# Ordering of the Pool engine's half-partition score sums and full-width output gating in the last head of phase 1

A Trainium2 kernel in raw Bass, reviewed for correctness before it was run.

## The reference

~~~python
import jax, jax.numpy as jnp
from jax import lax
import numpy as np
D_MODEL = 1024
BATCH = 1
SEQ = 128
DEPTH = 1
DEC_BATCH = 1
DEC_SEQ = 1024
PAST_LEN = 256
GRID_W = 64
HEAD_DIM = 64
N_HEADS = D_MODEL // HEAD_DIM
N_KV_HEADS = N_HEADS // 4
KV_GROUP = N_HEADS // N_KV_HEADS
ROPE_THETA = 10000.0
Q_BLOCK = 128
R_DK = 128
R_HEADS = D_MODEL // R_DK
R_DV = D_MODEL // R_HEADS
CHUNK = 64
D_FF = 2816
EPS = 1e-6
ATT_W = N_HEADS * HEAD_DIM
KV_W = N_KV_HEADS * HEAD_DIM
REC_K = R_HEADS * R_DK
REC_V = R_HEADS * R_DV
IN_WIDTHS = (ATT_W, KV_W, KV_W, REC_K, REC_K, REC_K, REC_V, REC_V, D_MODEL, D_MODEL)
IN_W = sum(IN_WIDTHS)
IN_SPLITS = tuple(int(s) for s in np.cumsum(IN_WIDTHS)[:-1])
kernel_name = "hybrid_gqa_hgrn2_diffusion_step"
def rmsnorm(x, gain):
    xf = x.astype(jnp.float32)
    y = xf * lax.rsqrt(jnp.mean(xf * xf, axis=-1, keepdims=True) + EPS)
    return (y * gain.astype(jnp.float32)).astype(x.dtype)
def axial_angles(n_tokens):
    rows = n_tokens // GRID_W
    row = jnp.repeat(jnp.arange(rows, dtype=jnp.float32), GRID_W)
    col = jnp.tile(jnp.arange(GRID_W, dtype=jnp.float32), rows)
    half = HEAD_DIM // 2
    inv_freq = 1.0 / (ROPE_THETA ** (jnp.arange(0, half, 2, dtype=jnp.float32) / half))
    return row[:, None] * inv_freq, col[:, None] * inv_freq
def _rotate(xa, ang):
    x1, x2 = jnp.split(xa, 2, axis=-1)
    cos = jnp.cos(ang)[None, :, None, :]
    sin = jnp.sin(ang)[None, :, None, :]
    return jnp.concatenate([x1 * cos - x2 * sin, x1 * sin + x2 * cos], axis=-1)
def apply_axial_rope(x, ang_row, ang_col):
    xf = x.astype(jnp.float32)
    half = HEAD_DIM // 2
    return jnp.concatenate([_rotate(xf[..., :half], ang_row), _rotate(xf[..., half:], ang_col)], axis=-1).astype(x.dtype)
def block_attention(q, k, v):
    B, Lq = q.shape[0], q.shape[1]
    nb = Lq // Q_BLOCK
    qb = q.reshape(B, nb, Q_BLOCK, N_KV_HEADS, KV_GROUP, HEAD_DIM).transpose(1, 0, 2, 3, 4, 5)
    kf = k.astype(jnp.float32)
    vf = v.astype(jnp.float32)
    scale = HEAD_DIM ** -0.5
    def one_block(qblk):
        s = jnp.einsum("bqkgd,bskd->bkgqs", qblk.astype(jnp.float32), kf) * scale
        p = jax.nn.softmax(s, axis=-1)
        return jnp.einsum("bkgqs,bskd->bqkgd", p, vf)
    o = lax.map(one_block, qb)
    return o.transpose(1, 0, 2, 3, 4, 5).reshape(B, Lq, ATT_W).astype(q.dtype)
def chunk_recurrence(q, k, v, g, s0):
    B, L, H, _ = q.shape
    DV = v.shape[-1]
    nc = L // CHUNK
    def to_chunks(a):
        return a.reshape(B, nc, CHUNK, H, a.shape[-1]).transpose(1, 0, 3, 2, 4)
    causal = jnp.tril(jnp.ones((CHUNK, CHUNK), jnp.float32))
    def step(S, inp):
        qc, kc, vc, gc = inp
        b = jnp.cumsum(gc, axis=2)
        b_last = b[:, :, -1:, :]
        q_dec = qc * jnp.exp(b)
        k_dec = kc * jnp.exp(-b)
        scores = jnp.einsum("bhtk,bhsk->bhts", q_dec, k_dec) * causal
        o = jnp.einsum("bhts,bhsv->bhtv", scores, vc) + jnp.einsum("bhtk,bhkv->bhtv", q_dec, S)
        S_new = jnp.exp(b_last[:, :, 0, :])[..., None] * S + jnp.einsum("bhsk,bhsv->bhkv", kc * jnp.exp(b_last - b), vc)
        return S_new, o
    S_fin, o = lax.scan(step, s0.astype(jnp.float32), (to_chunks(q), to_chunks(k), to_chunks(v), to_chunks(g)))
    return o.transpose(1, 0, 3, 2, 4).reshape(B, L, H, DV), S_fin
def token_mixer(h, w_in, w_o, q_gain, k_gain, r_gain, lb, ang_row, ang_col, ctx_k, ctx_v, s0_fwd, s0_bwd):
    B, L, _ = h.shape
    f32 = jnp.float32
    aq, ak, av, rq, rf_fwd, rf_bwd, ri, rg, za, zr = jnp.split(h @ w_in, IN_SPLITS, axis=-1)
    q = rmsnorm(aq.reshape(B, L, N_HEADS, HEAD_DIM), q_gain)
    k = rmsnorm(ak.reshape(B, L, N_KV_HEADS, HEAD_DIM), k_gain)
    v = av.reshape(B, L, N_KV_HEADS, HEAD_DIM)
    if ctx_k is None:
        k_all, v_all = k, v
    else:
        q = apply_axial_rope(q, ang_row, ang_col)
        k = apply_axial_rope(k, ang_row, ang_col)
        k_all = jnp.concatenate([k, ctx_k.astype(k.dtype)], axis=1)
        v_all = jnp.concatenate([v, ctx_v.astype(v.dtype)], axis=1)
    attn = block_attention(q, k_all, v_all)
    rqf = jax.nn.silu(rq.astype(f32)).reshape(B, L, R_HEADS, R_DK) * (R_DK ** -0.5)
    rif = ri.astype(f32).reshape(B, L, R_HEADS, R_DV)
    def gates(zf, lb_d):
        f = lb_d + (1.0 - lb_d) * jax.nn.sigmoid(zf.astype(f32).reshape(B, L, R_HEADS, R_DK))
        return 1.0 - f, jnp.log(f)
    k_f, g_f = gates(rf_fwd, lb[0])
    k_b, g_b = gates(rf_bwd, lb[1])
    if s0_fwd is None:
        s0_fwd = jnp.zeros((B, R_HEADS, R_DK, R_DV), f32)
        s0_bwd = jnp.zeros((B, R_HEADS, R_DK, R_DV), f32)
    o_f, S_f = chunk_recurrence(rqf, k_f, rif, g_f, s0_fwd)
    o_b, S_b = chunk_recurrence(rqf[:, ::-1], k_b[:, ::-1], rif[:, ::-1], g_b[:, ::-1], s0_bwd)
    o_rec = rmsnorm(o_f + o_b[:, ::-1], r_gain) * jax.nn.silu(rg.astype(f32)).reshape(B, L, R_HEADS, R_DV)
    rec = o_rec.reshape(B, L, REC_V).astype(h.dtype)
    merged = jax.nn.sigmoid(za) * attn + jax.nn.sigmoid(zr) * rec
    return merged @ w_o, k, v, S_f, S_b
def conv_ffn(h, w_up, conv_w, conv_b, w_down):
    u = h @ w_up
    up = jnp.pad(u, ((0, 0), (1, 1), (0, 0)))
    u = up[:, :-2] * conv_w[0] + up[:, 1:-1] * conv_w[1] + up[:, 2:] * conv_w[2] + conv_b
    a, b = jnp.split(u, 2, axis=-1)
    return (jax.nn.silu(a) * b) @ w_down
def adaln(cond, w, b):
    mod = (jax.nn.silu(cond) @ w + b).reshape(cond.shape[0], 6, D_MODEL)
    return tuple(mod[:, i][:, None, :] for i in range(6))
def setup_inputs(seed: int = 0) -> dict:
    key = jax.random.key(seed)
    ks = jax.random.split(key, 24)
    d = D_MODEL
    def nrm(k, shape, s):
        return jax.random.normal(k, shape, jnp.float32) * s
    return {
        "x_prompt": nrm(ks[0], (BATCH, SEQ, d), 1.0),
        "x_sample": nrm(ks[1], (DEC_BATCH, DEC_SEQ, d), 1.0),
        "c": nrm(ks[2], (DEC_BATCH, d), 1.0),
        "cache_k": nrm(ks[3], (DEC_BATCH, DEPTH, PAST_LEN, N_KV_HEADS, HEAD_DIM), 1.0),
        "cache_v": nrm(ks[4], (DEC_BATCH, DEPTH, PAST_LEN, N_KV_HEADS, HEAD_DIM), 1.0),
        "state_hgrn": nrm(ks[5], (DEC_BATCH, DEPTH, 2, R_HEADS, R_DK, R_DV), 0.5),
        "c_ctx": nrm(ks[6], (d,), 1.0),
        "ada_w": nrm(ks[7], (DEPTH, d, 6 * d), 0.5 * d ** -0.5),
        "ada_b": nrm(ks[8], (DEPTH, 6 * d), 0.02),
        "norm1": 1.0 + nrm(ks[9], (DEPTH, d), 0.02),
        "norm2": 1.0 + nrm(ks[10], (DEPTH, d), 0.02),
        "w_in": nrm(ks[11], (DEPTH, d, IN_W), d ** -0.5),
        "q_norm": 1.0 + nrm(ks[12], (DEPTH, HEAD_DIM), 0.02),
        "k_norm": 1.0 + nrm(ks[13], (DEPTH, HEAD_DIM), 0.02),
        "hgrn_lb_logits": nrm(ks[14], (2, DEPTH + 1, REC_K), 0.1),
        "hgrn_norm": 1.0 + nrm(ks[15], (DEPTH, R_DV), 0.02),
        "w_o": nrm(ks[16], (DEPTH, d, d), d ** -0.5),
        "w_up": nrm(ks[17], (DEPTH, d, 2 * D_FF), d ** -0.5),
        "conv_w": nrm(ks[18], (DEPTH, 3, 2 * D_FF), 3 ** -0.5),
        "conv_b": nrm(ks[19], (DEPTH, 2 * D_FF), 0.02),
        "w_down": nrm(ks[20], (DEPTH, D_FF, d), D_FF ** -0.5),
        "final_norm": 1.0 + nrm(ks[21], (d,), 0.02),
    }
def reference(x_prompt, x_sample, c, cache_k, cache_v, state_hgrn, c_ctx, ada_w, ada_b, norm1, norm2,
              w_in, q_norm, k_norm, hgrn_lb_logits, hgrn_norm, w_o, w_up, conv_w, conv_b, w_down, final_norm):
    lb_all = jnp.cumsum(jax.nn.softmax(hgrn_lb_logits.astype(jnp.float32), axis=1), axis=1)
    ang_row, ang_col = axial_angles(x_sample.shape[1])
    xp, xs = x_prompt, x_sample
    new_k, new_v, new_s = [], [], []
    for l in range(DEPTH):
        lb = lb_all[:, l].reshape(2, R_HEADS, R_DK)
        sh1, sc1, g1, sh2, sc2, g2 = adaln(c_ctx[None, :], ada_w[l], ada_b[l])
        h = rmsnorm(xp, norm1[l]) * (1.0 + sc1) + sh1
        out, k_c, v_c, s_f, s_b = token_mixer(h, w_in[l], w_o[l], q_norm[l], k_norm[l], hgrn_norm[l], lb,
                                              None, None, None, None, None, None)
        xp = xp + g1 * out
        h = rmsnorm(xp, norm2[l]) * (1.0 + sc2) + sh2
        xp = xp + g2 * conv_ffn(h, w_up[l], conv_w[l], conv_b[l], w_down[l])
        new_k.append(k_c)
        new_v.append(v_c)
        new_s.append(jnp.stack([s_f, s_b], axis=1).astype(xp.dtype))
        sh1, sc1, g1, sh2, sc2, g2 = adaln(c, ada_w[l], ada_b[l])
        h = rmsnorm(xs, norm1[l]) * (1.0 + sc1) + sh1
        out, _, _, _, _ = token_mixer(h, w_in[l], w_o[l], q_norm[l], k_norm[l], hgrn_norm[l], lb,
                                      ang_row, ang_col, cache_k[:, l], cache_v[:, l],
                                      state_hgrn[:, l, 0], state_hgrn[:, l, 1])
        xs = xs + g1 * out
        h = rmsnorm(xs, norm2[l]) * (1.0 + sc2) + sh2
        xs = xs + g2 * conv_ffn(h, w_up[l], conv_w[l], conv_b[l], w_down[l])
    y_prompt = rmsnorm(xp, final_norm)
    y_sample = rmsnorm(xs, final_norm)
    new_cache_k = jnp.stack(new_k, axis=1)
    new_cache_v = jnp.stack(new_v, axis=1)
    new_state_hgrn = jnp.stack(new_s, axis=1)
    return (y_prompt, y_sample, new_cache_k, new_cache_v, new_state_hgrn)
_drawn_inputs = setup_inputs
def setup_inputs(seed=0):
    import zlib
    import numpy as np
    out = dict(_drawn_inputs(seed))
    spreads = {}
    factors = {'cache_k': 8.0,
     'cache_v': 8.0,
     'state_hgrn': 8.0,
     'norm1': 2.889,
     'norm2': 8.0,
     'q_norm': 8.0,
     'k_norm': 7.841,
     'hgrn_norm': 8.0,
     'conv_b': 8.0,
     'final_norm': 7.484}
    for name, (base, spread) in spreads.items():
        noise = np.random.default_rng([zlib.crc32(name.encode()), seed]).standard_normal(out[name].shape)
        drawn = base * np.exp(spread * noise) if base else spread * noise
        out[name] = __import__('jax').numpy.asarray(drawn.astype(out[name].dtype))
    for name, factor in factors.items():
        out[name] = (out[name] * factor).astype(out[name].dtype)
    return out
~~~

## The kernel before

This version failed with a data race:

~~~text
RaceCondition: Serialization hazard (Pool instruction with Q7 core 0 reading SBUF partitions 64-79 then Pool instruction with Q7 core 4 reading SBUF partitions 64-79): the earlier instruction is Pool instruction #120 and engine Pool is only synchronized with Pool instructions through #116 when the current instruction issues; two Q7 cores both reading, or both writing, the same 16 SBUF partitions at the same time can corrupt data and hang the Pool engine (seen on trn2 hardware). Make the Pool engine wait for the earlier instruction's completion before it issues the current one.
Earlier instruction:
I-940 :  PL TensorTensor out=[dt.float32@masked_scores_set+33088:[[512, 64], [1, 64]]] in=[dt.float32@masked_scores_set+33088:[[512, 64], [1, 64]], dt.float32@masked_scores_set+33152:[[512, 64], [1, 64]]] op=AluOpType.add  update:S[r_last_sum]++1
Current instruction:
I-942 :  PL TensorTensor wait:S[r_o_out]>=132 out=[dt.float32@rec_out_set:[[1152, 128], [1, 384]]] in=[dt.float32@rec_out_set:[[1152, 128], [1, 384]], dt.float32@rg_set:[[1152, 128], [1, 384]]] op=AluOpType.mult  update:S[r_last_gated]++1
~~~

Parts that the change does not touch are left out, as marked.

~~~python
from contextlib import ExitStack
import concourse.bass as bass
from concourse import mybir
F32 = mybir.dt.float32
F32R = mybir.dt.float32r
BF16 = mybir.dt.bfloat16
ALU = mybir.AluOpType
ACT = mybir.ActivationFunctionType
LN_EXP = "natural_log_exp_and_others"
AX_X = mybir.AxisListType.X
P = 128
D = 1024
KC = D // P
T_CTX, T_LAT = 128, 1024
T = T_CTX + T_LAT
NT = T // P
G = 384
NG = T // G
HEAD = 64
NKV, GQ = 4, 4
PAST = 256
NKC = NT + PAST // P
CH = 64
NCH = NT
RH = 8
D_FF = 2816
FB = D_FF // P
EPS = 1e-6
B_Q, B_K, B_V, B_RQ, B_RFF, B_RFB, B_RI, B_RG, B_ZA, B_ZR = 0, 8, 10, 12, 20, 28, 36, 44, 52, 60
CHAIN2 = 31
RANGES = ((0, T_CTX), (T_CTX, T))
# ... lines 32 to 43 left out
def split_groups(g):
    lo, hi = g * G, (g + 1) * G
    return [(max(lo, a), min(hi, b), n) for n, (a, b) in enumerate(RANGES) if max(lo, a) < min(hi, b)]
def build(nc, a, outs):
    y_prompt, y_sample, out_k, out_v, out_state = outs
    rec_dram = nc.dram_tensor("rec_scratch", (RH, P, T), F32, kind="Internal").ap()
    mix_dram = nc.dram_tensor("mix_scratch", (KC, P, T), F32, kind="Internal").ap()
# ... lines 51 to 55 left out
    with ExitStack() as ctx:
        def sb(name, shape, dt=F32, c=ctx):
            return c.enter_context(nc.sbuf_tensor(name, shape, dt))
        def pb(name, shape, dt=F32, c=ctx):
            return c.enter_context(nc.psum_tensor(name, shape, dt))
        sems = []
        def sem(name):
            sems.append(nc.alloc_semaphore(name))
            return sems[-1]
        HH = sb("act_hi", [P, KC, T], F32R)
        HL = sb("act_lo", [P, KC, T], F32R)
        ident = sb("ident", [P, P])
        ones = sb("ones", [P, P])
        CW = sb("conv_t", [P, 4, 2 * FB])
        MOD = sb("mod", [P, 48, 2])
# ... lines 71 to 77 left out
        W = (sb("w_raw", [P, 2, KC, P]), sb("w_hi", [P, 3, KC, P], F32R), sb("w_lo", [P, 3, KC, P], F32R))
# ... lines 79 to 81 left out
        for done in spent:
            nc.release_semaphore(done)
        PS = pb("mix_ps", [P, 8, 512])
# ... lines 85 to 87 left out
MOD_NOW, MOD_LATER = (0, 2, 1, 3, 4, 5, 6), (7, 8, 9, 10, 11)
def phase0(nc, a, sb_, pb_, sem, W, w_in, first_units, HH, HL, ident, ones, CW, MOD, A1, A2, lb, lb1, lb1n, rgain, C2, SEL):
    with ExitStack() as ctx:
        def sb(name, shape, dt=F32):
            return ctx.enter_context(nc.sbuf_tensor(name, shape, dt))
        WR, WH, WL = W
        NCOL = len(MOD_NOW)
        AHEAD = 3
        VT = sb("vec_t", [P, 112])
# ... lines 97 to 99 left out
        X = sb("x0", [P, NT, D])
        AW = sb("ada_w", [P, AHEAD, KC, 512])
        MR = sb("mod_rows", [P, 2, 512])
        HF = sb("h_f32", [P, 3, 512])
        junk = sb("junk0", [P, D])
        SIL = sb("cond_silu", [P, 2, KC])
        CS = sb("cond_silu32", [P, KC, 32])
        SG = sb("cond_sig", [P, 2 * KC])
        LD = sb("lb_diff", [P, 2 * RH])
        SS = sb("ss0", [P, NT])
        RS = sb("rs0", [P, NT])
        vps = ctx.enter_context(nc.psum_tensor("vps", [P, 512], F32))
        aps = ctx.enter_context(nc.psum_tensor("ada_ps", [P, 2, 512], F32))
        mps = ctx.enter_context(nc.psum_tensor("mod_ps", [P, 512], F32))
        xps = ctx.enter_context(nc.psum_tensor("x_ps", [P, 4, 512], F32))
# ... lines 115 to 124 left out
        GR = [(0, 1, 0), (1, 5, 1), (5, 9, 1)]
        NX = 3 * KC
        X_FOR = {3: range(0, 6), 4: range(6, 15), 5: range(15, 20), 6: range(20, NX)}
# ... lines 128 to 303 left out
                    j, (t0, t1, _) = n // 3, GR[n % 3]
                    dve.wait_ge(hi_done, n + 1)
                    nc.vector.tensor_tensor(HL[:, j, t0 * P:t1 * P], HF[:, n % 3, 0:(t1 - t0) * P],
                                            HH[:, j, t0 * P:t1 * P].bitcast(F32), ALU.subtract).then_inc(lo_done, 1)
                for n in range(NX):
                    j, (t0, t1, grp) = n // 3, GR[n % 3]
                    if n in (0, 12):
                        first_modulation(n // 12)
                    if n % 3 < 2:
                        dve.wait_ge(xt_done, n + 1)
                        if n >= 3:
                            dve.wait_ge(lo_done, n - 1)
                        nc.vector.tensor_scalar(HF[:, n % 3, 0:(t1 - t0) * P], xps[:, n % 4, 0:(t1 - t0) * P],
                                                A1[:, j, grp:grp + 1], MOD[:, j, grp:grp + 1], ALU.mult, ALU.add).then_inc(hf_done, 1)
                    if n:
                        low_part(n - 1)
                low_part(NX - 1)
                dve.wait_ge(mod_t, NCOL)
                modulation(16, 28, vps)
def three_pass(nc, out, w_hi, w_lo, x_hi, x_lo, k, last):
    nc.tensor.matmul(out, w_hi, x_hi, start=(k == 0), stop=False)
    nc.tensor.matmul(out, w_hi, x_lo, start=False, stop=False)
    return nc.tensor.matmul(out, w_lo, x_hi, start=False, stop=last)
def load_qkv(sp, WR, w_in, w_in64, kv, u, done):
    if u < 2:
        sp.dma_start(WR[:, u], w_in[kv * 2 + (B_Q + u)]).then_inc(done, 16)
    else:
        sp.dma_start(WR[:, 0, :, 0:HEAD], w_in64[kv + 2 * B_K]).then_inc(done, 16)
        sp.dma_start(WR[:, 0, :, HEAD:P], w_in64[kv + 2 * B_V]).then_inc(done, 16)
def phase1(nc, a, sem, W, w_in64, HH, HL, ident, ones, lb, lb1, lb1n, rgain, w_in, rec_dram, out_state, spent, MOD, A2, C2, SEL):
    with ExitStack() as ctx:
        def sb(name, shape, dt=F32):
            return ctx.enter_context(nc.sbuf_tensor(name, shape, dt))
        def pb(name, shape):
            return ctx.enter_context(nc.psum_tensor(name, shape, F32))
        WR, WH, WL = W
        S = sb("states", [P, 2, NCH + 1, P])
        TK = sb("keys_values_t", [P, NT, 3, P])
        QI = sb("q_state", [P, 2, T])
        QKD = sb("q_k_dec", [P, 4, T])
        QD, KD = QKD[:, 0:2], QKD[:, 2:4]
        SIG = sb("sig_f", [P, 2, T])
        RQ, RIT, RG, ZR = sb("rq", [P, T]), sb("ri_t", [P, T]), sb("rg", [P, T]), sb("zr", [P, T])
        OT = sb("rec_out", [P, T])
        GB = sb("log_f", [P, 2, T])
        BB = sb("cum_log_f", [P, T])
        AM = sb("masked_scores", [P, 2, 2 * P])
        M2 = sb("causal2", [P, P + CH])
        EL, E1, E2, L1 = sb("chunk_decay", [P, 2, NCH]), sb("first_decay", [P, 2, NCH]), sb("second_decay", [P, NCH]), sb("first_log", [P, NCH])
        MK = sb("chunk_start", [P, T], BF16)
        EPSB = sb("eps_r", [P, 1])
        SQ = KD[:, 0]
        AW = QKD[:, :, :].rearrange("p a t -> p (a t)")[:, 0:KC * 512].rearrange("p (k c) -> p k c", k=KC)
        MR = OT[:, 0:1024].rearrange("p (a c) -> p a c", a=2)
        ada = a["ada_w"][0].rearrange("(k p) (b c) -> b p k c", p=P, c=512)
        ada_in, ada_done, ada_out, mod_t = sem("r_ada_in"), sem("r_ada_done"), sem("r_ada_out"), sem("r_mod_t")
        ada_zero, mod_sum, mod_ok = sem("r_ada_zero"), sem("r_mod_sum"), sem("r_mod_ok")
        proj = pb("proj_ps", [P, 2, 512])
        tps = pb("t_o_ps", [P, 2, 512])
        kvps = pb("kv_ps", [P, 2, 512])
        aps = pb("scores_ps", [P, 2, 512])
        raw_in = [sem("r_raw_in0"), sem("r_raw_in1")]
        w_go, w_hi, w_split = sem("r_w_go"), sem("r_w_hi"), sem("r_w_split")
        proj_done, proj_out = sem("r_proj_done"), sem("r_proj_out")
        log_f, cum_f, exp_f = sem("r_log_f"), sem("r_cum_f"), sem("r_exp_f")
        dir_ready, dve_ch = sem("r_dir_ready"), sem("r_dve_chain")
        t_done, t_out, t_out_v, kv_done = sem("r_t_done"), sem("r_t_out"), sem("r_t_out_dve"), sem("r_kv_done")
        st = [sem("r_state_f"), sem("r_state_b")]
        a_done, a_out, o_done, o_out = sem("r_a_done"), sem("r_a_out"), sem("r_o_done"), sem("r_o_out")
        a_mask = sem("r_a_mask")
        ss_done, ss_out, ss_inv = sem("r_ss_done"), sem("r_ss_out"), sem("r_ss_inv")
        rec_t, rec_ready = sem("r_rec_t"), sem("r_rec_ready")
        zr_sig, gate_ok = sem("r_zr_sig"), sem("r_gate_ok")
        last_sum = sem("r_last_sum")
        last_gate, last_gated, last_inv = sem("r_last_gate"), sem("r_last_gated"), sem("r_last_inv")
        s0_in, rec_store, st_store = sem("r_s0_in"), sem("r_rec_store"), sem("r_state_store")
        m_in, mk_ok, zero_ok = sem("r_mask_in"), sem("r_mk_ok"), sem("r_zero_ok")
        UNITS = (B_RQ, B_RFF, B_RFB, B_RI, B_ZR, B_RG)
        NU = len(UNITS)
        PG = NU * NG
        U_RQ, U_RFF, U_RFB, U_RI, U_ZR, U_RG = range(NU)
        THIRDS = ((0, 3), (3, 6), (6, KC))
        C_SPLIT, C_PROJ, C_OUT = 2, 9, 2
        FWD = [(c, NCH if c == 0 else c + 1) for c in range(NCH)]
        BWD = [(c, NCH if c == 0 else c - 1) for c in reversed(range(NCH))]
        NL = NCH - 1
        def t_bank(j):
            return (tps, kvps)[j // 2 % 2][:, j % 2]
        def links(d, j):
            return j + 1 - (d == 0 and j == NT - 1) - (d == 1 and j >= NT - 2)
        with nc.Block() as block:
            @block.sync
            def _(sp):
                sp.dma_start(M2[:, :], a["c_mask"]).then_inc(m_in, 16)
                def load(h, u):
                    sp.wait_ge(w_split, h * NU + (u - 2 + 1 + C_SPLIT))
                    sp.dma_start(WR[:, u % 2], w_in[h + UNITS[u]]).then_inc(raw_in[u % 2], 16)
                def load_next_phase(u):
                    sp.wait_ge(w_split, RH * NU + (u - 2 + 1 + C_SPLIT))
                    load_qkv(sp, WR, w_in, w_in64, 0, u, raw_in[u % 2])
                def first_states(r):
                    sp.dma_start(S[:, 0, 1, :], a["state_hgrn"][0, 0, 0][r]).then_inc(s0_in, 16)
                    sp.dma_start(S[:, 1, NCH - 1, :], a["state_hgrn"][0, 0, 1][r]).then_inc(s0_in, 16)
                def store_states(r):
                    for d in range(2):
                        sp.wait_ge(st[d], r * NL + NL)
                        sp.dma_start(out_state[0, 0, d][r], S[:, d, NCH, :]).then_inc(st_store, 16)
                def store_rec(r):
                    sp.wait_ge(rec_ready, r * NG + NG + 1)
                    sp.dma_start(rec_dram[r], OT[:, :]).then_inc(rec_store, 16)
                def window(r, last):
                    if last:
                        ahead = [lambda u=u: load_next_phase(u) for u in range(3)]
                    else:
                        ahead = [lambda u=u: load(r + 2, u) for u in range(4)]
                    load(r + 1, 4)
                    load(r + 1, 5)
                    store_states(r)
                    ahead[0]()
                    sp.wait_ge(o_done, r * NT + NT + 1)
                    first_states(r + 1)
                    ahead[1]()
                    store_rec(r)
                    for go in ahead[2:]:
                        go()
                def load_chunk(i):
                    if i:
                        sp.wait_ge(ada_done, i)
                    sp.dma_start(AW, ada[MOD_LATER[i]]).then_inc(ada_in, 16)
                load_chunk(0)
                load(0, 3)
                load(0, 4)
                first_states(0)
                load_chunk(1)
                load(0, 5)
                load_chunk(2)
                load_chunk(3)
                load(1, 0)
                load_chunk(4)
                for u in range(1, 4):
                    load(1, u)
                with sp.Fori(0, RH - 2) as r:
                    window(r, False)
                window(RH - 2, True)
                store_states(RH - 1)
                for g in range(NG):
                    sp.wait_ge(rec_ready, (RH - 1) * NG + g + 2)
                    sp.dma_start(rec_dram[RH - 1][:, g * G:(g + 1) * G], OT[:, g * G:(g + 1) * G]).then_inc(rec_store, 16)
                sp.wait_ge(rec_store, 16 * (RH - 1 + NG) + 1)
                sp.wait_ge(st_store, 32 * RH + 1)
            @block.gpsimd
            def _(pool):
                pool.sem_inc(w_split, C_SPLIT + 3)
                pool.sem_inc(w_hi, 3)
                pool.sem_inc(raw_in[0], 32)
                pool.sem_inc(raw_in[1], 16)
                for done in spent:
                    pool.sem_clear(done)
                def split(u, n0, raw, used):
                    pool.wait_ge(raw_in[u % 2], raw)
                    pool.wait_ge(proj_done, used)
                    pool.sem_inc(w_go, 1)
                    nc.gpsimd.tensor_copy(WH[:, u % 3], WR[:, u % 2]).then_inc(w_hi, 1)
                    pool.wait_ge(w_hi, n0 + (u + 1))
                    nc.gpsimd.tensor_tensor(WL[:, u % 3], WR[:, u % 2], WH[:, u % 3].bitcast(F32), ALU.subtract).then_inc(w_split, 1)
                def split_unit(r, u):
                    split(u, r * NU, r * 48 + 16 * (u // 2 + 1), r * PG + (NG * (u - 3) + NG + C_PROJ))
                for u in range(3, NU):
                    split_unit(0, u)
                with pool.Fori(1, RH) as r:
                    for u in range(NU):
                        split_unit(r, u)
                for u in range(3):
                    split(u, RH * NU, RH * 48 + (16, 16, 48)[u], RH * PG + NG * (u - 3) + NG + C_PROJ)
                pool.wait_ge(zr_sig, RH)
                nc.gpsimd.tensor_tensor(RG[:, :], RG[:, :], ZR[:, :], ALU.mult).then_inc(last_gate, 1)
                pool.wait_ge(last_gate, 1)
                for j in range(NT + 1):
                    if j < NT:
                        pool.wait_ge(a_mask, (RH - 1) * NT + j + 1)
                        nc.gpsimd.tensor_tensor(AM[0:CH, j % 2, 0:CH], AM[0:CH, j % 2, 0:CH], AM[0:CH, j % 2, P:P + CH], ALU.add)
                        nc.gpsimd.tensor_tensor(AM[CH:P, j % 2, CH:P], AM[CH:P, j % 2, CH:P], AM[CH:P, j % 2, P:P + CH], ALU.add).then_inc(last_sum, 1)
                    if j in (5, 8, 9):
                        g = (j - 4) // 2
                        cols = slice(g * G, (g + 1) * G)
                        pool.wait_ge(o_out, (RH - 1) * 2 * NT + 6 * (g + 1))
                        nc.gpsimd.tensor_tensor(OT[:, cols], OT[:, cols], RG[:, cols], ALU.mult).then_inc(last_gated, 1)
            @block.tensor
            def _(pe):
                pe.sem_inc(proj_done, C_PROJ)
                pe.sem_inc(t_done, 1)
                pe.sem_inc(o_done, 1)
                def unit_part(h, u, g, part):
                    n = NG * u + g
                    k0, k1 = THIRDS[part]
                    if part == 0:
                        if g == 0:
                            pe.wait_ge(w_split, h * NU + (u + 1 + C_SPLIT))
                        pe.wait_ge(proj_out, h * PG + (n - 2 + 1 + C_OUT))
                    for k in range(k0, k1):
                        m = three_pass(nc, proj[:, n % 2, 0:G], WH[:, u % 3, k], WL[:, u % 3, k],
                                       HH[:, k, g * G:(g + 1) * G], HL[:, k, g * G:(g + 1) * G], k, k == KC - 1)
                    if k1 == KC:
                        m.then_inc(proj_done, 1)
                def unit(h, u):
                    for g in range(NG):
                        for part in range(3):
                            unit_part(h, u, g, part)
                def transposes(r, j):
                    if j == 0:
                        pe.wait_ge(dir_ready, r * 2 + 3)
                    if j % 3 == 0:
                        pe.wait_ge(proj_out, r * PG + (NG * U_RI + j // 3 + 1 + C_OUT))
                    if j >= 4:
                        if j % 2:
                            pe.wait_ge(t_out_v, r * 4 + j // 2 - 1)
                        else:
                            pe.wait_ge(t_out, r * 5 + j // 2 - 1)
                    cols = slice(j * P, (j + 1) * P)
                    nc.tensor.transpose(t_bank(j)[:, 0:P], SIG[:, 0, cols], ident[:, :])
                    nc.tensor.transpose(t_bank(j)[:, P:2 * P], SIG[:, 1, cols], ident[:, :])
                    nc.tensor.transpose(t_bank(j)[:, 2 * P:3 * P], RIT[:, cols], ident[:, :]).then_inc(t_done, 1)
                def chunk_states(r, j):
                    if j == 0:
                        pe.wait_ge(t_out, r * 5 + 5)
                        pe.wait_ge(t_out_v, r * 4 + 4)
                    if j >= 2:
                        for d in range(2):
                            pe.wait_ge(st[d], r * NL + links(d, j - 2))
                    for d, order in enumerate((FWD, BWD)):
                        c = order[j][0]
                        m = nc.tensor.matmul(kvps[:, j % 2, d * P:(d + 1) * P], TK[:, c, d, :], TK[:, c, 2, :], start=True, stop=True)
                    m.then_inc(kv_done, 1)
                def scores(r, j, last=False):
                    if j >= 2:
                        pe.wait_ge(a_mask if last else a_out, r * NT + j - 1)
                    cols = slice(j * P, (j + 1) * P)
                    for d in range(2):
                        m = nc.tensor.matmul(aps[:, (j + 1) % 2, (1 - d) * P:(2 - d) * P], KD[:, d, cols], QD[:, d, cols], start=True, stop=True)
                    m.then_inc(a_done, 1)
                def outputs(r, j, last=False):
                    if j == 0:
                        pe.wait_ge(s0_in, r * 32 + 32)
                        for s in st:
                            pe.wait_ge(s, r * NL + NL)
                    if last:
                        pe.wait_ge(last_sum, j + 1)
                    else:
                        pe.wait_ge(a_out, r * NT + j + 1)
                    if j >= 2:
                        pe.wait_ge(o_out, r * 2 * NT + 2 * (j - 1))
                    o = tps[:, j % 2, 0:P]
                    m = nc.tensor.matmul(o, TK[:, j, 2, :], AM[:, j % 2, 0:P], start=True, stop=(j == 0))
                    for d in range(2 if j else 0):
                        m = nc.tensor.matmul(o, S[:, d, j, :], QI[:, d, j * P:(j + 1) * P], start=False, stop=(d == 1))
                    m.then_inc(o_done, 1)
                def sum_squares(r, g):
                    pe.wait_ge(o_out, r * 2 * NT + 6 * (g + 1))
                    if g == 2:
                        pe.wait_ge(ss_out, r * NG + 1)
                    nc.tensor.matmul(kvps[:, g % 2, 0:G], ones[:, :], SQ[:, g * G:(g + 1) * G], start=True, stop=True).then_inc(ss_done, 1)
                def chunk_columns(i):
                    if i == 0:
                        pe.wait_ge(ada_zero, 1)
                    pe.wait_ge(ada_in, 16 * (i + 1))
                    if i >= 2:
                        pe.wait_ge(ada_out, i - 1)
                    for k in range(KC):
                        q = k % 4
                        m = nc.tensor.matmul(aps[32 * q:32 * q + 2, i % 2, :], C2[:, k, :], AW[:, k, :], start=(k < 4), stop=(k >= 4))
                    m.then_inc(ada_done, 1)
                def chunk_rows(i):
                    pe.wait_ge(ada_out, i + 1)
                    for b in range(4):
                        n = 4 * i + b
                        m = nc.tensor.matmul(kvps[:, 0, 2 * n:2 * n + 2], MR[:, i % 2, b * P:(b + 1) * P], SEL[:, :], start=True, stop=True)
                    m.then_inc(mod_t, 1)
                for u in range(NU):
                    for g in range(NG):
                        n = NG * u + g
                        for part in range(3):
                            unit_part(0, u, g, part)
                        if n % 2 == 0 and 2 <= n <= 2 * len(MOD_LATER):
                            chunk_rows(n // 2 - 1)
                        if n % 2 and n < 2 * len(MOD_LATER):
                            chunk_columns(n // 2)
                pe.wait_ge(zero_ok, 3)
                pe.wait_ge(mod_ok, 1)
                with pe.Fori(0, RH - 1) as r:
                    for g in range(NG):
                        for part in range(3):
                            unit_part(r + 1, U_RQ, g, part)
                        for j in range(3 * g, 3 * g + 3):
                            transposes(r, j)
                    for g in range(NG):
                        for part in range(3):
                            unit_part(r + 1, U_RFF, g, part)
                            chunk_states(r, 3 * g + part)
                    for g in range(NG):
                        for part in range(3):
                            if (g, part) == (0, 0):
                                scores(r, 0)
                            unit_part(r + 1, U_RFB, g, part)
                            j = 3 * g + part
                            if j + 1 < NT:
                                scores(r, j + 1)
                            outputs(r, j)
                    for g in range(NG):
                        for part in range(3):
                            unit_part(r + 1, U_RI, g, part)
                            if (g, part) in ((0, 0), (0, 1), (1, 0)):
                                sum_squares(r, ((0, 0), (0, 1), (1, 0)).index((g, part)))
                    unit(r + 1, U_ZR)
                    unit(r + 1, U_RG)
                r = RH - 1
                for j in range(NT):
                    transposes(r, j)
                for j in range(NT):
                    chunk_states(r, j)
                scores(r, 0, True)
                for j in range(NT):
                    if j + 1 < NT:
                        scores(r, j + 1, True)
                    outputs(r, j, True)
                    if j in (3, 6):
                        sum_squares(r, j // 3 - 1)
                sum_squares(r, 2)
            @block.scalar
            def _(act):
                act.sem_inc(proj_out, C_OUT)
                def evacuate(h, u, g, dst, func):
                    n = NG * u + g
                    act.wait_ge(proj_done, h * PG + (n + 1 + C_PROJ))
                    nc.scalar.activation(dst[:, g * G:(g + 1) * G], proj[:, n % 2, 0:G], func).then_inc(proj_out, 1)
                def keys_values(r, j):
                    act.wait_ge(t_done, r * NT + j + 2)
                    nc.scalar.activation(TK[:, j].rearrange("p a b -> p (a b)"), t_bank(j)[:, 0:3 * P], ACT.Copy).then_inc(t_out, 1)
                def zr_gate(r):
                    act.wait_ge(proj_out, r * PG + (NG * U_ZR + NG + C_OUT))
                    nc.scalar.activation(ZR[:, :], ZR[:, :], ACT.Sigmoid).then_inc(zr_sig, 1)
                def out_evacuate(r, j):
                    if j == 0:
                        act.wait_ge(rec_store, r * 16 + 1)
                    act.wait_ge(o_done, r * NT + j + 2)
                    nc.scalar.activation(OT[:, j * P:(j + 1) * P], tps[:, j % 2, 0:P], ACT.Copy).then_inc(o_out, 1)
                    nc.scalar.activation(SQ[:, j * P:(j + 1) * P], tps[:, j % 2, 0:P], ACT.Square).then_inc(o_out, 1)
                def norm_root(r, g):
                    act.wait_ge(ss_done, r * NG + g + 2)
                    nc.scalar.activation(SQ[:, g * G:(g + 1) * G], kvps[:, g % 2, 0:G], ACT.Sqrt, scale=1.0 / P, bias=EPSB[:, 0:1]).then_inc(ss_out, 1)
                def gate_logs(h):
                    nc.scalar.preload_act_table_set(LN_EXP)
                    act.wait_ge(proj_out, h * PG + (NG * U_RFB + NG + C_OUT))
                    for d in range(2):
                        nc.scalar.activation(GB[:, d], SIG[:, d, :], ACT.Ln, bias=lb[:, bass.ds(h + d * RH, 1)],
                                             scale=lb1[:, bass.ds(h + d * RH, 1)]).then_inc(log_f, 1)
                def gate_exps(h, d):
                    act.wait_ge(cum_f, h * 2 + (d + 1))
                    nc.scalar.activation(E1[:, d, :], L1[:, :], ACT.Exp)
                    nc.scalar.activation(GB[:, d], BB[:, :], ACT.Exp)
                    nc.scalar.activation(BB[:, :], BB[:, :], ACT.Exp, scale=-1.0).then_inc(exp_f, 1)
                def chunk_evacuate(i):
                    act.wait_ge(ada_done, i + 1)
                    if i >= 2:
                        act.wait_ge(mod_t, i - 1)
                    nc.scalar.activation(MR[:, i % 2, :], aps[:, i % 2, :], ACT.Copy).then_inc(ada_out, 1)
                def rest_of_units(h, zr_free):
                    gate_logs(h)
                    evacuate(h, U_RI, 1, RIT, ACT.Copy)
                    evacuate(h, U_RI, 2, RIT, ACT.Copy)
                    gate_exps(h, 0)
                    if zr_free is not None:
                        act.wait_ge(gate_ok, zr_free)
                    evacuate(h, U_ZR, 0, ZR, ACT.Copy)
# ... lines 677 to 731 left out
            def _(dve):
# ... lines 733 to 839 left out
                def scale(g):
                    dve.wait_ge(last_gated, g + 1)
                    dve.wait_ge(last_inv, g + 2)
                    cols = slice(g * G, (g + 1) * G)
# ... lines 844 to 852 left out
def phase2(nc, a, sem, W, w_o, HH, HL, ident, w_in, w_in64, rec_dram, mix_dram, out_k, out_v, ps):
    with ExitStack() as ctx:
        def sb(name, shape, dt=F32):
            return ctx.enter_context(nc.sbuf_tensor(name, shape, dt))
        WR, W_HI, W_LO = W
        WX_HI, WX_LO = sb("w2_hi", [P, KC, P], F32R), sb("w2_lo", [P, KC, P], F32R)
        WH = [W_HI[:, 0], W_HI[:, 1], W_HI[:, 2], WX_HI[:, :, :]]
        WL = [W_LO[:, 0], W_LO[:, 1], W_LO[:, 2], WX_LO[:, :, :]]
        QKV = sb("qkv", [P, NT, G])
        REC = QKV[:, :, :].rearrange("p t c -> p (t c)")[:, 0:2 * T].rearrange("p (j t) -> p j t", j=2)
        KH = sb("keys_hi2", [P, NKC * P], F32R)
        KL = sb("keys_lo1", [HEAD + 1, NKC * P], F32R)
        V1 = sb("values_hi1", [P, NKC, P], F32R)
        V2 = sb("values_lo", [P, NKC, HEAD], F32R)
        PH = sb("probs_hi", [P, 4, 512], F32R)
        PL = sb("probs_lo", [P, 4, 512], F32R)
# ... lines 869 to 872 left out
        ATT = sb("attn_t", [P, 2, T])
        ZA = sb("za_gate", [P, 2, T])
        QK = 5 * HEAD
        HC = (NT - 1) * HEAD
        ROPE = sb("rope_ws", [P, 2 * HC + 3 * QK])
        COS, SIN = (ROPE[:, i * HC:(i + 1) * HC].rearrange("p (t d) -> p t d", d=HEAD) for i in range(2))
        R1 = ROPE[:, 2 * HC:2 * HC + 2 * QK].rearrange("p (t c) -> p t c", t=2)
        R2 = ROPE[:, 2 * HC + 2 * QK:2 * HC + 3 * QK]
        MIXED = ROPE[:, 0:T]
        R1P, R2P = (ATT[:, :, :].rearrange("p a t -> p (a t)")[:, i * 3 * QK:(i + 1) * 3 * QK].rearrange("p (t c) -> p t c", t=3)
                    for i in range(2))
        SS, RST, NV = sb("qk_ss", [P, 15]), sb("qk_rstd", [P, 15]), sb("qk_newton", [P, 15])
        MX = sb("row_max", [P, GQ, 3])
        RR = sb("inv_sum", [HEAD, 512])
        RN = sb("inv_sum_check", [HEAD, 512])
        CK, CV = sb("cache_k_in", [P, 2, HEAD]), sb("cache_v_in", [P, 2, HEAD])
        GN = sb("qk_gain", [P, 5, HEAD])
        EPSB = sb("eps_a", [P, 1])
        B_S, B_F, B_X, B_ST, B_PV, B_PROJ = 0, 1, 2, 3, 6, 6
# ... lines 892 to 909 left out
        NS = 9
        NSTEP = NKV * NS
        PER_KV = 1 + 10 * (NS - 1)
        SCALE = HEAD ** -0.5
        UNITS = [("g", 0, 0, 3), ("g", 0, 1, 0), ("q", 1, 1, 1), ("q", 1, 2, 2), ("q", 1, 0, 0), ("g", 1, 0, 3)]
        UNITS += [("q", 2, u, u) for u in range(3)] + [("g", 1, 1, 3)] + [("q", 3, u, u) for u in range(3)]
        UNITS += [("g", 2, 0, 3), ("g", 2, 1, 3), ("g", 3, 0, 3), ("g", 3, 1, 0)] + [("o", 0, u, u) for u in range(3)]
        UNIT_AT = {u[:3]: m for m, u in enumerate(UNITS)}
        LANDED = []
        for m, u in enumerate(UNITS):
            LANDED.append((LANDED[m - 2] if m >= 2 else 0) + (32 if u[0] == "q" and u[2] == 2 else 16))
        MIXED_AT = {31: 0, 32: 2, 33: 4}
        SPLIT_MID = {8: (7,), 17: (11,)}
        SPLIT_END = {3: (5,), 7: (6,), 8: (8,), 13: (9,), 16: (10,), 17: (12,), 19: (13,), 22: (14,), 26: (15,), 27: (16,), 31: (17,), 32: (18,), 33: (19,)}
# ... lines 924 to 942 left out
        LAST_COLS = [(0, G), (G, 2 * G), (2 * G, 8 * P), (8 * P, T)]
        X_USES, F_USES = [("q", 0), ("m", 0), ("q", 1)], []
        S_USES = [(("k", 0, g), B_S) for g in range(4)] + [(("c", 0), B_S)]
        PIECES = [(0, 0), (0, 1), (1, 0), (1, 1), (0, 2), (2, 0), (2, 1), (3, 0), (3, 1), (2, 2)]
        NP = len(PIECES)
        PIECES_AT = [(0, 1), (2,), (3, 4), (5,), (6, 7), (8,), (9,), (), (), ()]
# ... lines 949 to 963 left out
        X_AT = {u: i for i, u in enumerate(X_USES)}
        F_AT = {u: i for i, u in enumerate(F_USES)}
        S_AT = {u: i for i, (u, _) in enumerate(S_USES)}
# ... lines 967 to 970 left out
        TILE_AT = [(0, 2), (2, 4), (4, 6), (6, KC)]
        GATE_AT = {4: (0, 1), 5: (1, 2), 6: (2, 4), 7: (4, 6), 8: (6, 8)}
        def key_group(g):
            return range(3 * g, min(3 * g + 3, NKC))
        with nc.Block() as block:
            @block.sync
# ... lines 977 to 1228 left out
            def _(pe):
                X, F = ps[:, B_X, :], ps[:, B_F, :]
# ... lines 1231 to 1272 left out
                def key_transposes(kv, g):
                    pe.wait_ge(s_out, S_FREE["k", kv, g])
                    pe.wait_ge(rope_ok, NS * kv + min(3 * g + 3, NT))
                    if g == 3:
                        pe.wait_ge(ck_in, 16 * (kv + 1))
# ... lines 1278 to 1365 left out
                FILL_FROM = {0: 4, NKV - 1: 3}
# ... lines 1367 to 1623 left out
            def _(dve):
# ... lines 1625 to 1679 left out
                def put_max(s):
                    dve.wait_ge(s_out, S_AT["p", s, NP - 1] + 1)
                    dve.wait_ge(qs2_ok, s + 1)
                    nc.vector.tensor_reduce(QS2[:, :, HEAD], MX[:, :, :], AX_X, ALU.min).then_inc(mx_ok, 1)
                def low(s, i):
                    x = chunk(s, i)
# ... lines 1686 to 1832 left out
def phase3(nc, a, sem, W, HH, HL, MOD, CW, A2, X1, w_o, w_up, w_down, ident, ones, y_prompt, y_sample, ps):
    with ExitStack() as ctx:
        def sb(name, shape, dt=F32):
            return ctx.enter_context(nc.sbuf_tensor(name, shape, dt))
        W_RAW, WH, WL = W
        WX_RAW = sb("w3_raw", [P, KC, P])
        WR = [W_RAW[:, 0], W_RAW[:, 1], WX_RAW[:, :, :]]
        with ExitStack() as early:
            BIG = early.enter_context(nc.sbuf_tensor("w3_units", [P, 10, KC, P], F32R))
            LN = early.enter_context(nc.sbuf_tensor("norm_ws", [P, 6, G], F32))
        U, C = sb("up", [P, 2, T]), sb("conv", [P, 2, T])
        FN = sb("final_gain", [P, D])
        GF = sb("gated", [P, T])
        GH, GL, GH2, GL2 = (sb(n, [P, T], F32R) for n in ("gated_hi", "gated_lo", "gated_hi2", "gated_lo2"))
        LN_LEFT = sb("norm_ws_left", [P, 6 * G - T])
        SQ, PRE, ACC, RSB = LN[:, 0:2, :], LN[:, 2:4, :], LN[:, 4, :], LN[:, 5, :]
        Y = sb("xy", [P, 3, D])
        SS, RS = sb("ss5", [P, NT]), sb("rs5", [P, NT])
        EPSB = sb("eps5", [P, 1])
# ... lines 1852 to 1858 left out
        RING_UP, RING = 3, 5
# ... lines 1860 to 1869 left out
        ND = KC * NG
        C_UP, C_UO, C_DN = 6, RING_UP, RING
        F = FB - 1
        LAST = [(0, 0), (1, 0), (0, 1), (1, 1), (0, 2), (1, 2)]
        UG = [0, G + 2, 2 * G + 2, T]
        Y_DVE = NT - NT // NG
        def last_taps(g):
            lo, hi = g * G, (g + 1) * G
            out = []
            for tap, shift in ((0, -1), (2, 1)):
                for r0, r1 in RANGES:
                    t0, t1 = max(lo, r0 + (shift < 0)), min(hi, r1 - (shift > 0))
                    if t0 < t1:
                        out.append((tap, t0, t1, shift))
            return out
        TAPS = [len(last_taps(g)) for g in range(NG)]
        def taps_at(s, g):
            return 8 * F + sum(2 * TAPS[i] for i in range(g)) + (s + 1) * TAPS[g]
        OH = [WH[:, 0], WH[:, 1], WH[:, 2]] + [BIG[:, i] for i in range(5)]
        OL = [WL[:, 0], WL[:, 1], WL[:, 2]] + [BIG[:, 5 + i] for i in range(5)]
        B_SS, B_OUT, B_XT = 7, 0, 4
        FIRST = [(0, 0), (0, 1), (1, 0), (1, 1), (0, 2), (1, 2)]
# ... lines 1892 to 2364 left out
_INS = ["x_prompt", "x_sample", "c", "cache_k", "cache_v", "state_hgrn", "c_ctx", "ada_w", "ada_b", "norm1", "norm2",
        "w_in", "q_norm", "k_norm", "hgrn_lb_logits", "hgrn_norm", "w_o", "w_up", "conv_w", "conv_b", "w_down", "final_norm"]
_OUTS = [(1, T_CTX, D), (1, T_LAT, D), (1, 1, T_CTX, NKV, HEAD), (1, 1, T_CTX, NKV, HEAD), (1, 1, 2, RH, P, P)]
# ... lines 2368 to 2379 left out
def kernel(**inputs):
# ... lines 2381 to 2387 left out
    for n, v in given.items():
        arrays["in_" + n] = v
        aps[n] = nc.dram_tensor("in_" + n, v.shape, F32, kind="ExternalInput").ap()
    outs = [nc.dram_tensor(f"out_{i}", s, F32, kind="ExternalOutput").ap() for i, s in enumerate(_OUTS)]
# ... lines 2392 to 2395 left out
~~~

## The change

In the last head, the Pool engine folds the two directions' masked scores with 64-partition adds and, between them, multiplies finished column groups of the recurrence output by the gate over all 128 partitions. The two kinds of instruction place the same SBUF partitions on different Q7 cores, so neighbouring instructions could overlap. The change makes Pool wait for its latest score sum through `last_sum` before each gating multiply. It also makes Pool wait for that multiply through `last_gated` before the next sums.

~~~diff
--- before.py
+++ after.py
@@ -485,10 +485,12 @@
                         nc.gpsimd.tensor_tensor(AM[CH:P, j % 2, CH:P], AM[CH:P, j % 2, CH:P], AM[CH:P, j % 2, P:P + CH], ALU.add).then_inc(last_sum, 1)
                     if j in (5, 8, 9):
                         g = (j - 4) // 2
                         cols = slice(g * G, (g + 1) * G)
+                        pool.wait_ge(last_sum, min(j + 1, NT))
                         pool.wait_ge(o_out, (RH - 1) * 2 * NT + 6 * (g + 1))
                         nc.gpsimd.tensor_tensor(OT[:, cols], OT[:, cols], RG[:, cols], ALU.mult).then_inc(last_gated, 1)
+                        pool.wait_ge(last_gated, g + 1)
             @block.tensor
             def _(pe):
                 pe.sem_inc(proj_done, C_PROJ)
                 pe.sem_inc(t_done, 1)
~~~

## The check

The check is the build for the chip, then a run in the instruction-level simulator with its race detector on. The run must end, and the outputs must be finite and agree with the reference within bounds. The ways it can end:

A. it passes
B. a data race: two accesses to the same memory (SBUF, PSUM or DRAM) that nothing orders, a PSUM bank conflict among them
C. a semaphore race: a wait that different increments can meet, or an increment or clear that is not ordered with a wait and can change what the wait sees
D. deadlock or hang: instructions wait on each other for ever, whether the build finds the cycle, the simulator stops, or the run times out
E. NaN or inf turns up in an output or on the way
F. wrong values: finite, but they differ from the reference by more than the check allows
G. a read of memory that was never written or still holds another tile's data, or an access out of bounds
H. the build refuses the kernel: no space, an operand or instruction that the hardware rules do not allow, or a check of the builder such as low-precision accumulation
I. the chip stops the program with an error

## The review, before the run

**The reported race.** `AM[CH:P, ...]` starts at partition 64 and covers 64 partitions, so by the tool message core 0 reads partitions 64-79. The `OT` multiply covers 128 partitions, so core 4 reads them. The Trainium skill's GPSIMD Engine Reference says consecutive Pool instructions are no barrier between Q7 cores, so a completion wait is the right kind of repair.

**Wait before the multiply.** `pool.wait_ge(last_sum, min(j + 1, NT))` with NT = 9 asks for 6, 9 and 9 at j = 5, 8 and 9. Only the second add of each trip increments `last_sum`, giving 6, 9 and 9 by then. Every wait can be met. The first add has no increment, but it uses cores 0-3 on partitions 0-63, as the multiply does, and it precedes the counted add. This side is safe.

**Other neighbours in the Pool stream.** The `RG` by `ZR` multiply is followed by `pool.wait_ge(last_gate, 1)`, so the first half-partition add is ordered behind it. Within and between trips, the two half adds use the same four cores. After j = 5 the new wait orders the multiply before the sums of j = 6.

**Wait after the multiply.** `pool.wait_ge(last_gated, g + 1)` depends on g, which comes from `g = (j - 4) // 2` under `if j in (5, 8, 9)`:

- j = 5: 1 // 2 = 0. The multiply brings `last_gated` to 1 and the wait asks for 1. It is met.
- j = 8: 4 // 2 = 2, not 1. The multiply is the second one, so `last_gated` reaches 2 and the wait asks for 3.
- j = 9: 5 // 2 = 2. This would supply the third increment, but it comes after the wait of j = 8 in the same in-order stream.

The formula yields 0, 1, 2 for 5, 7, 9; with 8 in the tuple it yields 0, 2, 2. The only `.then_inc(last_gated, 1)` in the code shown is this multiply. No start offset is shown for it, and DVE's `scale` waits on plain `g + 1`, so it counts from zero. Pool therefore waits at j = 8 for an increment that only its own later instruction can give.

**Does execution get that far?** At j = 8 Pool waits for `o_out` at 126 + 18 = 144, which needs `outputs(r, 8)`. That needs `last_sum` at 9, supplied just before in the same trip. PE's `sum_squares` calls at j = 3 and j = 6 need `o_out` at 132 and 138, from outputs 0-2 and 3-5. Nothing shown there needs `last_gated`. If omitted DVE code put `scale(1)` before the last mask, the stall would only come earlier.

**What follows.** `scale(2)` waits for `last_gated` at 3 and stops DVE. Pool and DVE never leave the block, so phase 1 never completes.

**Values, if the wait were absent.** Column group 1 of `OT` would never be multiplied by `RG`, and group 2 would be multiplied twice. The old version carried this index fault too, but its race was reported at the j = 5 multiply (`r_o_out >= 132`, columns from 0), before the fault could show.

**Races before the stall.** The j = 8 multiply touches columns 768-1151 after all 18 `o_out` increments of this head, so ACT's writes are ordered before it. `scale(1)` works on columns 384-767, which Pool does not touch. `last_sum` and `last_gated` are each raised by one engine in order, so no wait is ambiguous. Shapes, dtypes and allocation are unchanged, and the previous version built.

**Least trust:** the `last_gated` wait at j = 8, where g is 2 and only two increments exist.

Chances: A 2%, B 3%, C 1%, D 91%, E 0%, F 2%, G 0%, H 1%, I 0%.

Forecast: D

## The result

The version deadlocked.

~~~text
DeadlockException: Deadlock detected!
simulate(): machine quiescent with 5 timeline(s) still parked — deadlock:
  core 0 I-3154: parked on SemWait { wait: SyncWait { sync_type: semaphore, id: 169, ant_name: Some("r_last_gated"), wait_mode: sem_ge_imm, wait_value: Some(3), wait_reg: None }, receive_overhead_ns: 11 }
  core 0 I-3162: parked on SemWait { wait: SyncWait { sync_type: semaphore, id: 97, ant_name: Some("barrier_Pool_Activation_PE_DVE_SP_release"), wait_mode: sem_ge_imm, wait_value: Some(1), wait_reg: None }, receive_overhead_ns: 4 }
  core 0 I-3164: parked on SemWait { wait: SyncWait { sync_type: semaphore, id: 97, ant_name: Some("barrier_Pool_Activation_PE_DVE_SP_release"), wait_mode: sem_ge_imm, wait_value: Some(1), wait_reg: None }, receive_overhead_ns: 12 }
  core 0 I-766: parked on SemWait { wait: SyncWait { sync_type: semaphore, id: 164, ant_name: Some("r_rec_ready"), wait_mode: sem_ge_imm, wait_value: Some(25), wait_reg: None }, receive_overhead_ns: 0 }
  core 0 I-959: parked on SemWait { wait: SyncWait { sync_type: semaphore, id: 169, ant_name: Some("r_last_gated"), wait_mode: sem_ge_imm, wait_value: Some(3), wait_reg: None }, receive_overhead_ns: 8 }
  Core 0: PL waits for an instruction of its own.
  The program has branches, so an instruction said to be still to come may never run.
  Core 0: PL is stuck at I-959 (EventSemaphore, just before kernel.py:491): r_last_gated (Sem169) is 2 and must be >= 3. PL I-960 (TensorTensor, kernel.py:491) would add 1, but comes 1 instruction after this wait, on the same engine.
  Core 0: DVE is stuck at I-3154 (EventSemaphore, just before kernel.py:846): r_last_gated (Sem169) is 2 and must be >= 3. PL I-960 (TensorTensor, kernel.py:491) would add 1, but comes 1 instruction after I-959, where PL is stuck.
  Core 0: SP is stuck at I-766 (DMACopy, kernel.py:451): r_rec_ready (Sem164) is 24 and must be >= 25. DVE I-3155 (TensorScalarPtr, kernel.py:846) would add 1, but comes 1 instruction after I-3154, where DVE is stuck.
  Core 0: ACT is stuck at I-3162 (EventSemaphore, just before kernel.py:1460): barrier_Pool_Activation_PE_DVE_SP_release (Sem97) is 0 and must be >= 1. PL I-3171 (EventSemaphore, just before kernel.py:1084) would add 4, but comes 5 instructions after I-959, where PL is stuck; 2 more instructions would add to it.
[cut]
~~~

## The repair

A later version passed the same check. Against the failing version:

~~~diff
--- before.py
+++ after.py
@@ -477,20 +477,20 @@
                     split(u, RH * NU, RH * 48 + (16, 16, 48)[u], RH * PG + NG * (u - 3) + NG + C_PROJ)
                 pool.wait_ge(zr_sig, RH)
                 nc.gpsimd.tensor_tensor(RG[:, :], RG[:, :], ZR[:, :], ALU.mult).then_inc(last_gate, 1)
                 pool.wait_ge(last_gate, 1)
                 for j in range(NT + 1):
                     if j < NT:
                         pool.wait_ge(a_mask, (RH - 1) * NT + j + 1)
                         nc.gpsimd.tensor_tensor(AM[0:CH, j % 2, 0:CH], AM[0:CH, j % 2, 0:CH], AM[0:CH, j % 2, P:P + CH], ALU.add)
                         nc.gpsimd.tensor_tensor(AM[CH:P, j % 2, CH:P], AM[CH:P, j % 2, CH:P], AM[CH:P, j % 2, P:P + CH], ALU.add).then_inc(last_sum, 1)
-                    if j in (5, 8, 9):
-                        g = (j - 4) // 2
+                    if j in (5, 8, NT):
+                        g = (5, 8, NT).index(j)
                         cols = slice(g * G, (g + 1) * G)
                         pool.wait_ge(last_sum, min(j + 1, NT))
                         pool.wait_ge(o_out, (RH - 1) * 2 * NT + 6 * (g + 1))
                         nc.gpsimd.tensor_tensor(OT[:, cols], OT[:, cols], RG[:, cols], ALU.mult).then_inc(last_gated, 1)
                         pool.wait_ge(last_gated, g + 1)
             @block.tensor
             def _(pe):
                 pe.sem_inc(proj_done, C_PROJ)
                 pe.sem_inc(t_done, 1)
~~~

## Why

**The lines.** The group index comes from `g = (j - 4) // 2` under `if j in (5, 8, 9)`. It yields 0, 2, 2 instead of 0, 1, 2. That line was already in the version before. The change added `pool.wait_ge(last_gated, g + 1)`, which makes Pool wait on a count derived from that index. Until then, no Pool wait used `g` to count Pool's own multiplies.

**Code order on Pool.** The increments come from the multiply with `.then_inc(last_gated, 1)`, line 491 counting from the hunk header.

- j = 5: g = 0. The multiply makes `last_gated` 1 and the wait asks for 1.
- j = 8: g = 2. The multiply makes `last_gated` 2 and the wait asks for 3. This is where Pool stops.
- j = 9: g = 2. Its multiply would make 3, but it stands after the wait of j = 8 in the same stream.

The tool message matches. PL is stuck at I-959 with `r_last_gated (Sem169) is 2 and must be >= 3`. I-960, a TensorTensor at kernel.py:491, would add 1 but `comes 1 instruction after this wait, on the same engine`. Two multiplies have run, so I-959 is the wait of j = 8 and I-960 the multiply of j = 9. Pool is both waiter and holder.

**The other engines.** DVE stands at I-3154, also waiting for 3. By `dve.wait_ge(last_gated, g + 1)` that is `scale(2)`, whose increment is Pool's I-960. SP stands at `r_rec_ready` 24, needing 25: `(RH - 1) * NG + g + 2` is 21 + 2 + 2 for its g = 2. DVE's I-3155, behind I-3154, would supply it. ACT has reached the barrier, which Pool has not joined. I-3164 waits at the same barrier; the cut message does not name its engine, and PE is the one left over.

**The repair.** `g = (5, 8, NT).index(j)` gives 0, 1, 2. Each wait then asks for 1, 2 and 3, just after the multiply that supplies that count. This is a cure. The same `g` sets `cols` and the `o_out` wait, so the second multiply now covers columns 384-767 after `o_out` reaches 132 + 6 = 138, instead of columns 768-1151 after 144. `if j in (5, 8, NT)` changes nothing, since NT is 9. The two waits added for the race stay, and the repaired version passed.

Dropping the last wait instead (not run) would remove this stall, since three multiplies would still be issued. It would also take away the order which that wait gives the j = 5 multiply before the sums of j = 6. By the code shown, moreover, Pool would never gate columns 384-767 and would gate columns 768-1151 twice.

**Not settled.** No run shows those wrong values; the old version stopped at its race and this one at its deadlock. In the failing run SP had passed its wait for `rec_ready` 24, so it had gone on to store column group 1 without Pool's gate multiply, but nothing compared it.

## On a chip

By the code a chip would hang too: Pool would wait for an increment that only its own later instruction gives. The Trainium skill's page "Debugging Trainium Hangs" lists unsatisfiable semaphore waits as a cause of kernel hangs; no run on a chip is shown.

## The review in hindsight

The review was right about the letter and the place. The deciding step was to evaluate the index for each listed trip instead of trusting the tuple: "j = 8: 4 // 2 = 2, not 1. The multiply is the second one, so `last_gated` reaches 2 and the wait asks for 3." It then checked that the third increment stands later in the same Pool stream, and that no other increment of `last_gated` appears in the code shown.

It also asked whether execution reaches j = 8 at all, by following `o_out` and `last_sum` through PE. The parked list bears this out: Pool is at exactly that wait and DVE at `scale(2)`.

It added that the same index gates the wrong columns, and explained by the `r_o_out >= 132` wait why the earlier version's race report hid this. The repair, which changes the index and keeps the wait, agrees with that reading. No real flaw shows in it.

## What to carry to other kernels

When a change adds a wait whose value comes from an existing index expression, evaluate that expression for every trip and set it beside the number of increments issued so far. An engine that waits on its own semaphore for more than its earlier instructions have added can never go on, unless the semaphore starts above zero or something else increments it. A race reported early in a loop says nothing of later trips, so the lines around it need the same count before a wait is built on them.
